# A change to a kernel

A Trainium2 kernel in Tile for eight cores. Each change is traced through the code before it is run; then its result is given, and at the end why.

## The inputs

From the reference program:

~~~python
D_MODEL = 1024
BATCH = 1
SEQ = 1024
DEPTH = 1
GRID_W = 64
D_CONV = 512
CONV_WIDTH = 31
N_HEADS = 8
HEAD_DIM = 64
D_ATTN = N_HEADS * HEAD_DIM
WIN_H_MAX = 8
WIN_W = 16
N_EXPERTS = 64
TOP_K = 8
N_GROUPS = 8
TOPK_GROUPS = 4
D_EXPERT = 256
D_SHARED = 256
ROUTE_SCALE = 2.5
DISPATCH_BLOCK = 128
EPS = 1e-6
SPLITS = (D_CONV, 2 * D_CONV, 2 * D_CONV + D_ATTN, 2 * D_CONV + 2 * D_ATTN,
          2 * D_CONV + 3 * D_ATTN, 2 * D_CONV + 3 * D_ATTN + D_MODEL)
D_IN = 2 * D_CONV + 3 * D_ATTN + 2 * D_MODEL
kernel_name = 'hybrid_conformer_natten_moe_block'
_drawn_inputs = setup_float32
def setup_float32(seed: int = 0) -> dict:
    key = jax.random.key(0)
    ks = jax.random.split(key, 24)
    L = DEPTH
    f32 = jnp.float32
    def nrm(k, shape, scale):
        return jax.random.normal(k, shape, f32) * scale
    return {
        'x': nrm(ks[0], (BATCH, SEQ, D_MODEL), 1.0),
        'norm_mix_g': 1.0 + nrm(ks[1], (L, D_MODEL), 0.02),
        'w_in': nrm(ks[2], (L, D_MODEL, D_IN), D_MODEL ** -0.5),
        'q_norm_g': 1.0 + nrm(ks[3], (L, HEAD_DIM), 0.02),
        'k_norm_g': 1.0 + nrm(ks[4], (L, HEAD_DIM), 0.02),
        'rpb': nrm(ks[5], (L, N_HEADS, 2 * WIN_H_MAX - 1, 2 * WIN_W - 1), 0.5),
        'conv_dw_w': nrm(ks[6], (L, CONV_WIDTH, 1, D_CONV), CONV_WIDTH ** -0.5),
        'conv_dw_b': nrm(ks[7], (L, D_CONV), 0.02),
        'conv_ln_g': 1.0 + nrm(ks[8], (L, D_CONV), 0.02),
        'conv_ln_b': nrm(ks[9], (L, D_CONV), 0.02),
        'w_conv_out': nrm(ks[10], (L, D_CONV, D_MODEL), D_CONV ** -0.5),
        'w_attn_out': nrm(ks[11], (L, D_ATTN, D_MODEL), D_ATTN ** -0.5),
        'w_o': nrm(ks[12], (L, D_MODEL, D_MODEL), D_MODEL ** -0.5),
        'norm_ffn_g': 1.0 + nrm(ks[13], (L, D_MODEL), 0.02),
        'w_router': nrm(ks[14], (L, D_MODEL, N_EXPERTS), D_MODEL ** -0.5),
        'router_bias': nrm(ks[15], (L, N_EXPERTS), 0.01),
        'w_exp_gate': nrm(ks[16], (L, N_EXPERTS, D_MODEL, D_EXPERT), D_MODEL ** -0.5),
        'w_exp_up': nrm(ks[17], (L, N_EXPERTS, D_MODEL, D_EXPERT), D_MODEL ** -0.5),
        'w_exp_down': nrm(ks[18], (L, N_EXPERTS, D_EXPERT, D_MODEL), D_EXPERT ** -0.5),
        'w_sh_gate': nrm(ks[19], (L, D_MODEL, D_SHARED), D_MODEL ** -0.5),
        'w_sh_up': nrm(ks[20], (L, D_MODEL, D_SHARED), D_MODEL ** -0.5),
        'w_sh_down': nrm(ks[21], (L, D_SHARED, D_MODEL), D_SHARED ** -0.5),
    }
def setup_float32(seed=0):
    import zlib
    import numpy as np
    out = dict(_drawn_inputs(seed))
    spreads = {}
    factors = {'q_norm_g': 2.783, 'k_norm_g': 2.877}
    for name, (base, spread) in spreads.items():
        noise = np.random.default_rng([zlib.crc32(name.encode()), seed]).standard_normal(out[name].shape)
        drawn = base * np.exp(spread * noise) if base else spread * noise
        out[name] = __import__('jax').numpy.asarray(drawn.astype(out[name].dtype))
    for name, factor in factors.items():
        out[name] = (out[name] * factor).astype(out[name].dtype)
    return out
def setup_inputs():
    return {k: jnp.asarray(v).astype(jnp.bfloat16) for k, v in setup_float32(0).items()}
~~~

## The kernel

This version passes the check below. Parts that the changes do not touch are left out, as marked.

~~~python
import numpy as np
import ml_dtypes
from concourse import bass, mybir
from concourse.replica_groups import get_cc_xor_peer_info
BF = mybir.dt.bfloat16
F16 = mybir.dt.float16
F32 = mybir.dt.float32
ALU = mybir.AluOpType
ACTF = mybir.ActivationFunctionType
AX = mybir.AxisListType
EPS = 1e-6
BIG = 1e30
C8 = ("core_a", "core_b", "hbm")
GROUP = [list(range(8))]
CAP = 32
# ... lines 16 to 25 left out
def kernel(tc, ins, outs):
    nc = tc.nc
    bf16np, f16np = ml_dtypes.bfloat16, np.float16
    ld = nc.sync.dma_start
    mm = nc.tensor.matmul
    V, A, G = nc.vector, nc.scalar, nc.gpsimd
    def after(inst, earlier):
# ... lines 33 to 39 stand in the diff
            after(i, flow[-DEPTH])
        flow.append(i)
        return i
    def bulk_rows(dst, src, step=128):
        k = src.shape[0] // 128
        q = step // 128
# ... lines 46 to 71 stand in the diff
            return ps.tile(shape, dt, name=name, tag="b2", bufs=2)
        xo = pp.tile([128, 1024], BF, name="xo")
        ld(out=xo[:], in_=ins["x"][0])
        gmb = pp.tile([128, 1024], BF, name="gmb")
        ld(out=gmb[:], in_=ins["norm_mix_g"][0:1, :].to_broadcast([128, 1024]))
        lda = nc.scalar.dma_start
        def const(arr, dt, name):
            t = pp.tile(list(arr.shape), dt, name=name)
            src = nc.inline_tensor(arr, name=name + "_c")
            lda(out=t[:], in_=src[:, :])
            return t
# ... lines 83 to 93 stand in the diff
        wca = pp.tile([128, 8, 1024], BF, name="wca")
        wcv, wat = wca[:, 0:4], wca[:, 4:8]
        wo = pp.tile([128, 8, 1024], BF, name="wo")
        wsg = pp.tile([128, 8, 512], BF, name="wsg")
        wsd = pp.tile([128, 2, 1024], BF, name="wsd")
        wrt = pp.tile([128, 8, 64], BF, name="wrt")
        NPRE = 5
        weg = [pp.tile([128, 8, 512], BF, name=f"weg{e}") for e in range(NPRE)]
        wed = [pp.tile([128, 2, 1024], BF, name=f"wed{e}") for e in range(NPRE)]
# ... lines 103 to 105 left out
        ctr = pp.tile([128, 8, 64], F16, name="ctr")
        atr = pp.tile([128, 8, 64], F16, name="atr")
        gr = pp.tile([128, 8, 256], F16, name="gr")
        z = pp.tile([128, 512], F16, name="z")
        zt = pp.tile([128, 512], F16, name="zt")
        zs = pp.tile([128, 512], F16, name="zs")
        cat = pp.tile([128, 8, 128], F16, name="cat")
        lnst = pp.tile([128, 16], F32, name="lnst")
        with tc.manual_schedule(engines={mybir.EngineType.PE, mybir.EngineType.DVE, mybir.EngineType.Activation}):
            with tc.sbuf_pool(name="p1", bufs=1) as p1:
                wi = p1.tile([128, 8, 576], BF, name="wi")
                win = ins["w_in"][0].rearrange("(k p) f -> p k f", p=128)
# ... lines 118 to 126 stand in the diff
                inside = (cols[None, :] >= cs[:, None]) & (cols[None, :] < cs[:, None] + 16)
                msk = np.where(np.concatenate([inside, inside], 0), 0.0, BIG).astype(bf16np)
# ... lines 129 to 141 stand in the diff
                V.tensor_tensor(out=rs[:], in0=ss[:, 0:1], in1=ss[:, 1:2], op=ALU.add)
                V.tensor_scalar(rs[:], rs[:], 1.0 / 1024, EPS, op0=ALU.mult, op1=ALU.add)
                G.tensor_tensor(out=rs[:], in0=rs[:], in1=expo[:, 0:1], op=ALU.pow)
                hts, htos = [], []
                for i in range(2):
# ... lines 147 to 155 left out
                    hts.append(p1.tile([128, 8, 4, 128], F16, name=f"ht{i}"))
                hd = [t[:].rearrange("p r k t -> p r (k t)") for t in hts]
                with tc.collective(replica_groups=GROUP, shared_outs=hd, sems=2, stream="A") as cc:
                    incs = []
                    for i in range(2):
                        incs.append(cc.remote_dma_broadcast_einops(hd[i], htos[i][:], remote_sem=cc.sems[i],
                                                                   repeat="R p f -> S p R f"))
                    trig = cc.last_trigger
                    for i in range(2):
                        cc.wait_inc(cc.sems[i], incs[i], acquire=[hd[i]])
                def hcol(k, lo, hi):
                    return hts[k // 4][:, lo:hi, k % 4, :]
                flow.append(trig)
                flow.extend([trig] * (DEPTH - 1))
                for h in range(2):
                    src = bass.AP(rpd, (1 - h) * 160 + 16, [[1, 64], [160, 14], [1, 64]])
                    bulk(out=braw[h * 64:(h + 1) * 64], in_=src)
                qg = p1.tile([64, 2], BF, name="qg")
                ld(out=qg[:, 0:1], in_=ins["q_norm_g"][0].unsqueeze(1))
                ld(out=qg[:, 1:2], in_=ins["k_norm_g"][0].unsqueeze(1))
                dwb0 = p1.tile([128, 1], BF, name="dwb0")
                for i in range(2):
# ... lines 178 to 183 stand in the diff
                V.memset(wtab[:], 0.0)
                for lo, p, j0, k0, n in ((0, 0, 1, 1, 15), (0, 1, 1, 0, 16), (64, 0, 0, 0, 16), (64, 1, 1, 1, 15)):
                    V.tensor_scalar(wtab[lo:lo + 64, j0:j0 + n, p], wps[lo:lo + 64, bass.ds(k0, n, step=2)], 0.5, None, op0=ALU.mult)
                diag = p1.tile([128, 17, 2, 64], F16, name="diag")
# ... lines 188 to 203 left out
                bulk_rows(wsg[:, :, 0:256], ins["w_sh_gate"][0], 512)
                bulk_rows(wsg[:, :, 256:512], ins["w_sh_up"][0], 512)
                bulk_rows(wsd, ins["w_sh_down"][0])
                def load_expert(e):
# ... lines 208 to 215 stand in the diff
                qT = p1.tile([64, 1024], F16, name="qT")
# ... lines 217 to 262 stand in the diff
                                    in0=qkf[:, sl, :].rearrange("p a (b d) -> p (a b) d", d=64),
                                    in1=qrs[:, pr * 4:pr * 4 + 4].unsqueeze(2).to_broadcast([128, 4, 64]), op=ALU.mult)
                def transpose_qk(pr):
                    tps = b1([128, 2, 128], F16, "tps")
                    for i in range(2):
                        nc.tensor.transpose(tps[:, i, :], qn[:, pr * 2 + i, :], id16)
# ... lines 269 to 287 stand in the diff
                blk = {}
                def rows(b):
                    if b < 2:
                        return 0, 8, bt[:, 6 - 2 * b:14 - 2 * b, :]
# ... lines 292 to 294 left out
                def att_scores(b):
                    r0, nr, bias = rows(b)
                    n = nr * 64
                    sps = b2([128, 1024], F32, "sps")
                    mm(sps[:, 0:512], lhsT=qT[:, b * 128:(b + 1) * 128], rhs=kT[:, r0 * 64:r0 * 64 + 512], start=True, stop=True)
                    if nr == 9:
                        mm(sps[:, 512:576], lhsT=qT[:, b * 128:(b + 1) * 128], rhs=kT[:, r0 * 64 + 512:r0 * 64 + 576], start=True, stop=True)
                    sm = p1.tile([128, 576], F32, name="sm", bufs=2)
                    mn = p1.tile([128, 1], F32, name="mn", bufs=2)
                    V.tensor_tensor_reduce(out=sm[:, 0:n], in0=sps[:, 0:n], in1=bias.rearrange("p a b -> p (a b)"), scale=1.0, scalar=3e38,
                                           op0=ALU.add, op1=ALU.min, accum_out=mn[:])
                    pe = p1.tile([128, 576], F16, name="pe", bufs=3)
                    sume = p1.tile([128, 1], F32, name="sume", bufs=3)
                    A.activation(pe[:, 0:n], sm[:, 0:n], ACTF.Exp, scale=-1.0, bias=mn[:], accum_out=sume[:])
                    blk[b] = (pe, sume)
# ... lines 310 to 336 left out
                def gate_steps(n):
                    for m, h, k in gates[:n]:
                        if k == 0:
                            gtile[0] = b1([128, 512], F32, "gps")
                        gps = gtile[0]
                        mm(gps[:], lhsT=wi[:, k, 320 + m * 128:448 + m * 128], rhs=hcol(k, h * 4, h * 4 + 4),
                           start=k == 0, stop=k == 7)
# ... lines 344 to 391 stand in the diff
                for t in (wca, wo):
                    weg.append(t[:, 0:4].rearrange("p a (b f) -> p (a b) f", b=2))
                    wed.append(t[:, 4:6])
                ycs = []
                for hf in range(2):
                    yc = b1([128, 4, 128], F32, "yc")
                    for j in range(4):
                        c0 = (hf * 4 + j) * 128
# ... lines 400 to 412 left out
                mT = p2.tile([128, 8, 128], F16, name="mT")
                for hf in range(2):
                    ya = b1([128, 4, 128], F32, "ya")
                    for j in range(4):
                        c0 = (hf * 4 + j) * 128
                        for k in range(4):
                            mm(ya[:, j, :], lhsT=wat[:, k, c0:c0 + 128], rhs=cat[:, 4 + k, :], start=k == 0, stop=k == 3)
                    t2 = p2.tile([128, 4, 128], F16, name="t2", bufs=2)
                    V.scalar_tensor_tensor(out=t2[:], in0=gr[:, hf * 4:hf * 4 + 4, 128:256], scalar=1.0, in1=ya[:], op0=ALU.add, op1=ALU.mult)
                    V.tensor_tensor(out=mT[:, hf * 4:hf * 4 + 4, :], in0=t1s[hf][:], in1=t2[:], op=ALU.add)
# ... lines 423 to 438 stand in the diff
                    for k in range(4):
                        nc.tensor.transpose(h2p[:, k, :], x2g[:, n * 512 + k * 128:n * 512 + (k + 1) * 128], id16)
                    A.copy(h2T[:, n * 4:n * 4 + 4], h2p[:])
                s1 = p2.tile([128, 1], F32, name="s1")
                V.tensor_tensor(out=s1[:], in0=ss2[:, 0:1], in1=ss2[:, 1:2], op=ALU.add)
                V.tensor_scalar(s1[:], s1[:], 1.0 / 1024, EPS, op0=ALU.mult, op1=ALU.add)
                r2 = p2.tile([128, 1], F32, name="r2")
# ... lines 446 to 453 stand in the diff
                sps2 = b2([128, 512], F32, "sps2")
                for k in range(8):
                    mm(sps2[:], lhsT=h2T[:, k, :], rhs=wsg[:, k, :], start=k == 0, stop=k == 7)
                sc = p2.tile([128, 64], F32, name="sc")
                A.activation(sc[:], lps[:], ACTF.Exp, scale=nr2[:])
                h2 = p2.tile([128, 1024], F16, name="h2")
                V.tensor_scalar(h2[:], x2g[:], r2[:], None, op0=ALU.mult)
                V.tensor_scalar(sc[:], sc[:], 1.0, None, op0=ALU.add)
                V.reciprocal(sc[:], sc[:])
                bs = p2.tile([128, 64], F32, name="bs")
                V.tensor_tensor(out=bs[:], in0=sc[:], in1=rbb[:], op=ALU.add)
                m8 = p2.tile([128, 8, 8], F32, name="m8")
# ... lines 466 to 471 left out
                V.tensor_scalar(gs[:], gs[:], g8[:, 3:4], None, op0=ALU.is_ge)
                V.tensor_scalar(gs[:], gs[:], 1.0, BIG, op0=ALU.subtract, op1=ALU.mult)
                V.tensor_tensor(out=bs[:].rearrange("p (g e) -> p g e", g=8), in0=bs[:].rearrange("p (g e) -> p g e", g=8),
                                in1=gs[:].unsqueeze(2).to_broadcast([128, 8, 8]), op=ALU.add)
# ... lines 476 to 481 stand in the diff
                V.reciprocal(wsum[:], wsum[:])
                wt16 = p2.tile([128, 64], F16, name="wt16")
                V.tensor_scalar(wt16[:], wt[:], wsum[:], 1.25, op0=ALU.mult, op1=ALU.mult)
                hr2 = p2.tile([128, 2], F32, name="hr2")
                V.tensor_scalar(hr2[:, 0:1], r2[:], 0.5, None, op0=ALU.mult)
                V.tensor_tensor(out=hr2[:, 1:2], in0=hr2[:, 0:1], in1=r2[:], op=ALU.mult)
# ... lines 488 to 608 stand in the diff
~~~

## The check

Each version is built for the chip and then run in the instruction-level simulator with its race detector on. The run must end, and the outputs must be finite and agree with the reference within bounds. A version can fail by a data race, a semaphore race, a deadlock, NaN or inf, wrong values, a read of memory that it has not written, or a refusal by the build. The simulator fills memory that was never written with NaN and refuses most reads of bytes that still belong to an earlier tile. Tile gives a tile its slot at its first write; tiles of one tag take their slots in the order in which the code first writes them, while other ready work may be reordered; a deadlock over slots is found when the kernel is built. The race detector takes semaphore waits and drains, with what follows from them, as order. Queue order serves between TensorE's matmuls and transposes, except in the row-tile case below; on another engine it does not order a compute instruction's write after an earlier compute instruction's read, whatever the distance. It also counts as data races, when nothing orders them, two engines on one PSUM bank and 32-partition quadrant, reads included; two matmuls from different row tiles of one tiling mode into one bank and quadrant; and two Pool instructions in which different Q7 cores both read or both write the same 16 partitions, the cores being counted from each operand's start partition. A wait on an engine's compute instruction covers its earlier compute instructions. Most reads of SBUF or PSUM bytes last written under another tensor's name are refused, padding included.

## Change 1, to the kernel above

~~~diff
--- before.py
+++ after.py
@@ -33,7 +33,7 @@
         tc.add_manual_dep(inst.ins, earlier.ins.name,
                           mybir.DependencyInfo(mybir.DependencyClass.Sync, mybir.DependencyReason.DATA), reason="order")
     flow = []
-    DEPTH = 4
+    DEPTH = 3
     def bulk(out, in_):
         i = ld(out=out, in_=in_)
         if len(flow) >= DEPTH:
@@ -46,26 +46,33 @@
         v = src.rearrange("(k p) f -> p k f", p=128)
         for i in range(0, k, q):
             bulk(dst[:, i:i + q], v[:, i:i + q])
+    def hold(trigger):
+        flow.extend([trigger] * DEPTH)
     def exchange(dst, src, stream, **pat):
         with tc.collective(replica_groups=GROUP, shared_outs=[dst], sems=1, stream=stream) as cc:
             inc = cc.remote_dma_broadcast_einops(dst, src, remote_sem=cc.sems[0], **pat)
             cc.wait_inc(cc.sems[0], inc, acquire=[dst])
-    def gather(dst, src, stream):
-        with tc.collective(replica_groups=GROUP, shared_outs=[dst], sems=1, stream=stream) as cc:
+            return cc.last_trigger
+    def gather(dsts, srcs, stream):
+        with tc.collective(replica_groups=GROUP, shared_outs=dsts, sems=len(dsts), stream=stream) as cc:
             for arm in tc.SwitchCoreId([mybir.EngineType.Pool], n=128):
                 rank = arm.logical % 8
                 if rank:
                     peer = get_cc_xor_peer_info(arm.logical, rank, node_id_4=arm.node_id_4)
-                    cc.remote_dma(dst[:, rank], src, remote_sem=cc.sems[0], pid=peer.peer_pid,
-                                  routing_id=peer.peer_routing_id, dma_engine_mask=peer.peer_dma_mask)
+                    for dst, src, sem in zip(dsts, srcs, cc.sems):
+                        cc.remote_dma(dst[:, rank], src, remote_sem=sem, pid=peer.peer_pid,
+                                      routing_id=peer.peer_routing_id, dma_engine_mask=peer.peer_dma_mask)
                 else:
-                    cc.wait_entry_barrier(synchronizes=[dst])
+                    cc.wait_entry_barrier(synchronizes=dsts)
                     total = 0
                     for r in range(1, 8):
                         peer = get_cc_xor_peer_info(arm.logical + r, r, node_id_4=arm.node_id_4)
                         total += bin(peer.peer_dma_mask).count("1")
-                    cc.wait_inc(cc.sems[0], total, acquire=[dst])
-    with tc.sbuf_pool(name="persist", bufs=1) as pp, tc.psum_pool(name="psum", bufs=1) as ps:
+                    for dst, sem in zip(dsts, cc.sems):
+                        cc.wait_inc(sem, total, acquire=[dst])
+    with tc.sbuf_pool(name="persist", bufs=1) as pp:
+        psa_pool = tc.psum_pool(name="psa", bufs=1)
+        ps = psa_pool.__enter__()
         def b1(shape, dt, name):
             return ps.tile(shape, dt, name=name, tag="b1", bufs=4)
         def b2(shape, dt, name):
@@ -83,11 +90,6 @@
         c16 = const(np.concatenate([np.eye(128), np.tile(np.eye(64), (2, 1)), np.triu(np.ones((128, 128)), 1),
                                     np.tile(np.arange(1, CAP + 1), (128, 1))], 1).astype(f16np), F16, "c16")
         id16, i2, tri, iot = c16[:, 0:128], c16[:, 128:192], c16[:, 192:320], c16[:, 320:320 + CAP]
-        rpd = nc.dram_tensor("rpd", [15, 160], BF)
-        zz = nc.inline_tensor(np.zeros((15, 160), bf16np), name="zz_c")
-        lda(out=rpd[:, 0:64], in_=zz[:, 0:64])
-        lda(out=rpd[:, 95:160], in_=zz[:, 95:160])
-        lda(out=rpd[:, 64:95], in_=ins["rpb"][0, 0])
         pid = nc.sync.partition_id()
         expo = pp.tile([128, 8], F32, name="expo")
         V.memset(expo[:], -0.5)
@@ -118,9 +120,6 @@
                 def wcols(parts):
                     return [ld(out=wi[:, :, off:off + width], in_=win[:, :, bass.ds(pid * width + base, width)])
                             for off, base, width in parts]
-                dww = p1.tile([31, 2, 64], BF, name="dww")
-                for i in range(2):
-                    lda(out=dww[:, i, :], in_=ins["conv_dw_w"][0, :, 0, :])
                 wcols(((0, 1024, 64), (64, 1536, 64), (128, 2048, 64), (192, 0, 64), (256, 512, 64)))
                 cols = np.arange(64)
                 cs = np.clip(cols - 8, 0, 48)
@@ -129,13 +128,21 @@
                 flip = np.zeros((128, 128), np.float32)
                 for i in range(64):
                     flip[63 - i, i] = flip[127 - i, 64 + i] = -1.0
-                cbf = const(np.concatenate([msk.astype(np.float32), flip, np.eye(128)[:, 0:32]], 1).astype(bf16np), BF, "cbf")
-                mask, flt, idb = cbf[:, 0:64], cbf[:, 64:192], cbf[:, 192:224]
                 braw = p1.tile([128, 14, 64], BF, name="braw")
                 junk = p1.tile([128, 512], F16, name="junk")
                 junkv = p1.tile([128, 512], BF, name="junkv")
                 ss = p1.tile([128, 2], F32, name="ss")
                 A.activation(junk[:], xo[:, 0:512], ACTF.Square, accum_out=ss[:, 0:1])
+                dww = p1.tile([31, 2, 64], BF, name="dww")
+                for i in range(2):
+                    lda(out=dww[:, i, :], in_=ins["conv_dw_w"][0, :, 0, :])
+                cbf = const(np.concatenate([msk.astype(np.float32), flip, np.eye(128)[:, 0:32]], 1).astype(bf16np), BF, "cbf")
+                mask, flt, idb = cbf[:, 0:64], cbf[:, 64:192], cbf[:, 192:224]
+                rpd = nc.dram_tensor("rpd", [15, 160], BF)
+                zz = nc.inline_tensor(np.zeros((15, 160), bf16np), name="zz_c")
+                lda(out=rpd[:, 0:64], in_=zz[:, 0:64])
+                lda(out=rpd[:, 95:160], in_=zz[:, 95:160])
+                lda(out=rpd[:, 64:95], in_=ins["rpb"][0, 0])
                 V.tensor_tensor_reduce(out=junkv[:], in0=xo[:, 512:1024], in1=xo[:, 512:1024], scale=1.0, scalar=0.0,
                                        op0=ALU.mult, op1=ALU.add, accum_out=ss[:, 1:2])
                 rs = p1.tile([128, 1], F32, name="rs")
@@ -178,6 +185,10 @@
                     ld(out=dwb0[i * 64:(i + 1) * 64, :], in_=ins["conv_dw_b"][0].unsqueeze(1))
                 qgf = p1.tile([64, 1], F32, name="qgf")
                 dwb = p1.tile([128, 1], F32, name="dwb")
+                def warm(n, ptile):
+                    for _ in range(n):
+                        mm(ptile[:, 0:512], lhsT=id16, rhs=xo[:, 0:512], start=True, stop=True)
+                warm(7, b2([128, 512], F32, "warm"))
                 wps = b1([128, 31], F32, "wps")
                 mm(wps[:], lhsT=dww[:].rearrange("p a b -> p (a b)"), rhs=idb[0:31, 0:31], start=True, stop=True)
                 wtab = p1.tile([128, 17, 2], F16, name="wtab")
@@ -208,8 +219,7 @@
                     bulk_rows(weg[e][:, :, 0:256], ins["w_exp_gate"][0, e], 512)
                     bulk_rows(weg[e][:, :, 256:512], ins["w_exp_up"][0, e], 512)
                     bulk_rows(wed[e], ins["w_exp_down"][0, e])
-                for e in range(NPRE):
-                    load_expert(e)
+                load_expert(0)
                 qkf = p1.tile([128, 8, 128], F32, name="qkf")
                 qn = p1.tile([128, 8, 128], F16, name="qn")
                 vt = p1.tile([128, 8, 64], F16, name="vt")
@@ -217,46 +227,40 @@
                 kT = p1.tile([64, 1024], F16, name="kT")
                 qss = p1.tile([128, 16], F32, name="qss")
                 qrs = p1.tile([128, 16], F32, name="qrs")
+                aps = [b2([128, 512], F32, f"aps{h}") for h in range(2)]
                 qps = [b1([128, 2, 192], F32, f"qps{pr}") for pr in range(4)]
                 for kh in range(2):
+                    for h in range(2):
+                        for k in range(kh * 4, kh * 4 + 4):
+                            mm(aps[h][:], lhsT=wi[:, k, 192:320], rhs=hcol(k, h * 4, h * 4 + 4), start=k == 0, stop=k == 7)
                     for pr in range(4):
                         for i in range(2):
                             for k in range(kh * 4, kh * 4 + 4):
                                 t = pr * 2 + i
                                 mm(qps[pr][:, i, :], lhsT=hcol(k, t, t + 1), rhs=wi[:, k, 0:192],
                                    start=(k == 0 and i == 0), stop=(k == 7 and i == 1), skip_group_check=True)
-                sqs = []
+                u = p1.tile([128, 528], F16, name="u")
+                V.memset(u[:, 0:8], 0.0)
+                V.memset(u[:, 520:528], 0.0)
+                for h in range(2):
+                    th = p1.tile([64, 512], F16, name="th", bufs=2)
+                    A.activation(th[:], aps[h][64:128], ACTF.Tanh, scale=0.5)
+                    for p in range(2):
+                        V.scalar_tensor_tensor(out=u[p * 64:(p + 1) * 64, 8 + h * 256:264 + h * 256],
+                                               in0=th[:, bass.ds(p, 256, step=2)], scalar=1.0,
+                                               in1=aps[h][0:64, bass.ds(p, 256, step=2)], op0=ALU.add, op1=ALU.mult)
+                jq = p1.tile([128, 64], F32, name="jq")
                 for pr in range(4):
                     sl = slice(pr * 2, pr * 2 + 2)
                     A.copy(qkf[:, sl, :], qps[pr][:, :, 0:128])
-                    V.tensor_copy(vt[:, sl, :], qps[pr][:, :, 128:192])
-                    sq = p1.tile([128, 256], F32, name="sq", bufs=4)
-                    G.tensor_tensor(out=sq[:], in0=qkf[:, sl, :], in1=qkf[:, sl, :], op=ALU.mult)
-                    sqs.append(sq)
-                for pr in range(4):
+                    A.copy(vt[:, sl, :], qps[pr][:, :, 128:192])
+                    for i in range(4):
+                        v64 = qkf[:, pr * 2 + i // 2, (i % 2) * 64:(i % 2) * 64 + 64]
+                        V.tensor_tensor_reduce(out=jq[:], in0=v64, in1=v64, scale=1.0, scalar=0.0, op0=ALU.mult, op1=ALU.add,
+                                               accum_out=qss[:, pr * 4 + i:pr * 4 + i + 1])
                     s4 = slice(pr * 4, pr * 4 + 4)
-                    V.tensor_reduce(qss[:, s4], sqs[pr][:].rearrange("p (a d) -> p a d", d=64), axis=AX.X, op=ALU.add)
                     V.tensor_scalar(qss[:, s4], qss[:, s4], 1.0 / 64, EPS, op0=ALU.mult, op1=ALU.add)
                     G.tensor_tensor(out=qrs[:, s4], in0=qss[:, s4], in1=expo[:, 0:4], op=ALU.pow)
-                aps = b2([128, 2, 512], F32, "aps")
-                for h in range(2):
-                    for k in range(8):
-                        mm(aps[:, h, :], lhsT=wi[:, k, 192:320], rhs=hcol(k, h * 4, h * 4 + 4), start=k == 0, stop=k == 7)
-                bt = p1.tile([128, 14, 64], BF, name="bt")
-                for hf in range(2):
-                    fps = b1([128, 7, 64], F32, "fps")
-                    mm(fps[:], lhsT=flt, rhs=braw[:, hf * 7:hf * 7 + 7, :], start=True, stop=True)
-                    V.tensor_tensor(out=bt[:, hf * 7:hf * 7 + 7, :], in0=fps[:],
-                                    in1=mask.unsqueeze(1).to_broadcast([128, 7, 64]), op=ALU.add)
-                bi = p1.tile([128, 9, 64], BF, name="bi")
-                V.tensor_copy(bi[:], bt[:, 2:11, :])
-                V.memset(bi[0:64, 8, :], BIG)
-                V.memset(bi[64:128, 0, :], BIG)
-                V.scalar_tensor_tensor(out=qgf[:], in0=qg[:, 0:1], scalar=-0.125, in1=qg[:, 1:2], op0=ALU.mult, op1=ALU.mult)
-                V.tensor_copy(dwb[:], dwb0[:])
-                u = p1.tile([128, 528], F16, name="u")
-                V.memset(u[:, 0:8], 0.0)
-                V.memset(u[:, 520:528], 0.0)
                 def norm_qk(pr):
                     sl = slice(pr * 2, pr * 2 + 2)
                     V.tensor_tensor(out=qn[:, sl, :].rearrange("p a (b d) -> p (a b) d", d=64),
@@ -269,19 +273,30 @@
                     cl = slice(pr * 256, pr * 256 + 256)
                     A.activation(qT[:, cl], tps[0:64].rearrange("p a b -> p (a b)"), ACTF.Copy, scale=qgf[:])
                     V.tensor_copy(kT[:, cl], tps[64:128].rearrange("p a b -> p (a b)"))
-                def gated(h):
-                    th = p1.tile([64, 512], F16, name="th", bufs=2)
-                    A.activation(th[:], aps[64:128, h, :], ACTF.Tanh, scale=0.5)
-                    for p in range(2):
-                        V.scalar_tensor_tensor(out=u[p * 64:(p + 1) * 64, 8 + h * 256:264 + h * 256],
-                                               in0=th[:, bass.ds(p, 256, step=2)], scalar=1.0,
-                                               in1=aps[0:64, h, bass.ds(p, 256, step=2)], op0=ALU.add, op1=ALU.mult)
-                for pr in range(4):
-                    norm_qk(pr)
+                V.scalar_tensor_tensor(out=qgf[:], in0=qg[:, 0:1], scalar=-0.125, in1=qg[:, 1:2], op0=ALU.mult, op1=ALU.mult)
+                V.tensor_copy(dwb[:], dwb0[:])
+                bt = p1.tile([128, 14, 64], BF, name="bt")
+                for hf in range(2):
+                    fps = b1([128, 7, 64], F32, "fps")
+                    mm(fps[:], lhsT=flt, rhs=braw[:, hf * 7:hf * 7 + 7, :], start=True, stop=True)
+                    V.tensor_tensor(out=bt[:, hf * 7:hf * 7 + 7, :], in0=fps[:],
+                                    in1=mask.unsqueeze(1).to_broadcast([128, 7, 64]), op=ALU.add)
+                bi = p1.tile([128, 9, 64], BF, name="bi")
+                G.tensor_copy(bi[:], bt[:, 2:11, :])
+                G.memset(bi[0:64, 8, :], BIG)
+                G.memset(bi[64:128, 0, :], BIG)
+                norm_qk(0)
+                norm_qk(1)
+                cps = b2([128, 512], F32, "cps")
+                def conv(lo, hi):
+                    for j in range(lo, hi):
+                        mm(cps[:], lhsT=diag[:, j].rearrange("p q c -> p (q c)"), rhs=u[:, j:j + 512], start=j == 0, stop=j == 16)
+                conv(0, 9)
                 transpose_qk(0)
                 transpose_qk(1)
-                gated(0)
-                gated(1)
+                norm_qk(2)
+                norm_qk(3)
+                conv(9, 17)
                 transpose_qk(2)
                 transpose_qk(3)
                 oa = p1.tile([128, 8, 64], F16, name="oa")
@@ -344,48 +359,48 @@
                         if k == 7:
                             A.activation(gt[:, h * 4:(h + 1) * 4, m, :], gps[:].rearrange("p (a b) -> p a b", a=4), ACTF.Tanh, scale=0.5)
                     del gates[:n]
-                att_scores(0)
-                att_scores(1)
-                cps = b1([128, 512], F32, "cps")
-                for j in range(17):
-                    mm(cps[:], lhsT=diag[:, j].rearrange("p q c -> p (q c)"), rhs=u[:, j:j + 512], start=j == 0, stop=j == 16)
                 cv = p1.tile([64, 1024], F16, name="cv")
                 A.activation(cv[:, bass.ds(0, 512, step=2)], cps[0:64], ACTF.Identity, bias=dwb[0:64])
                 V.tensor_scalar(cv[:, bass.ds(1, 512, step=2)], cps[64:128], dwb[64:128], None, op0=ALU.add)
+                att_scores(0)
+                gate_steps(4)
+                ctp = b1([128, 8, 64], F16, "ctp")
+                for j in range(8):
+                    nc.tensor.transpose(ctp[:, j, :], cv[:, j * 128:(j + 1) * 128], id16[0:64, 0:64])
+                ct = p1.tile([128, 8, 64], F16, name="ct")
+                V.tensor_copy(ct[:], ctp[:])
+                exchange(ctr[:], ct[:], "A", rearrange="R p S f -> S p R f")
+                att_scores(1)
+                gate_steps(4)
+                c2 = ctr[:].rearrange("p r f -> p (r f)")
                 for b in range(8):
                     att_transpose(b)
                     if b + 2 < 8:
                         att_scores(b + 2)
-                    gate_steps(5)
-                    if b == 0:
-                        ctp = b1([128, 8, 64], F16, "ctp")
-                        for j in range(8):
-                            nc.tensor.transpose(ctp[:, j, :], cv[:, j * 128:(j + 1) * 128], id16[0:64, 0:64])
-                        ct = p1.tile([128, 8, 64], F16, name="ct")
-                        V.tensor_copy(ct[:], ctp[:])
-                        exchange(ctr[:], ct[:], "A", rearrange="R p S f -> S p R f")
+                    gate_steps(4)
                     att_out(b)
-                    if b == 3:
+                    if b == 2:
                         V.tensor_scalar(lnr[:], lnb[:], 0.5, None, op0=ALU.mult)
-                        c2 = ctr[:].rearrange("p r f -> p (r f)")
                         V.bn_stats(lnst[:, 0:6], c2)
                         V.bn_aggr(lnst[:, 8:10], lnst[:, 0:6])
                         V.tensor_scalar(lnst[:, 10:11], lnst[:, 9:10], EPS, None, op0=ALU.add)
                         G.tensor_tensor(out=lnst[:, 11:12], in0=lnst[:, 10:11], in1=expo[:, 0:1], op=ALU.pow)
-                    if b == 4:
+                    if b == 3:
                         V.tensor_scalar(z[:], c2, lnst[:, 8:9], lnst[:, 11:12], op0=ALU.subtract, op1=ALU.mult)
                         V.tensor_tensor(out=z[:], in0=z[:], in1=lnr[:, 0], op=ALU.mult)
                         V.tensor_tensor(out=z[:], in0=z[:], in1=lnr[:, 1], op=ALU.add)
                         A.activation(zt[:], z[:], ACTF.Tanh)
+                    if b == 4:
+                        V.scalar_tensor_tensor(out=zs[:], in0=zt[:], scalar=1.0, in1=z[:], op0=ALU.add, op1=ALU.mult)
                     if b == 5:
-                        V.scalar_tensor_tensor(out=zs[:], in0=zt[:], scalar=1.0, in1=z[:], op0=ALU.add, op1=ALU.mult)
-                    if b == 6:
                         exchange(gr[:], gt[:].rearrange("p s m t -> p s (m t)"), "C", rearrange="R p S f -> S p R f")
                         p4 = b1([128, 4, 128], F16, "p4")
                         for k in range(4):
                             nc.tensor.transpose(p4[:, k, :], zs[:, k * 128:(k + 1) * 128], id16)
                         V.tensor_copy(cat[:, 0:4, :], p4[:])
-                exchange(atr[:], oa[:], "B", rearrange="R p S f -> S p R f")
+                hold(exchange(atr[:], oa[:], "B", rearrange="R p S f -> S p R f"))
+                for e in range(1, NPRE):
+                    load_expert(e)
             with tc.sbuf_pool(name="p2", bufs=1, reuse_waits="tile") as p2:
                 weg.append(p2.tile([128, 8, 512], BF, name="weg5"))
                 wed.append(p2.tile([128, 2, 1024], BF, name="wed5"))
@@ -423,16 +438,16 @@
                 x2 = p2.tile([128, 1024], F32, name="x2")
                 x2g = p2.tile([128, 1024], F16, name="x2g")
                 h2T = p2.tile([128, 8, 128], F16, name="h2T")
-                xps = b2([128, 2, 512], F32, "xps")
+                xps = [b2([128, 512], F32, f"xps{n}") for n in range(2)]
                 ss2 = p2.tile([128, 2], F32, name="ss2")
                 junk2 = p2.tile([128, 512], F16, name="junk2")
                 for jh in range(2):
                     for n in range(2):
                         for j in range(jh * 4, jh * 4 + 4):
-                            mm(xps[:, n, :], lhsT=mT[:, j, :], rhs=wo[:, j, n * 512:(n + 1) * 512], start=j == 0, stop=j == 7)
+                            mm(xps[n][:], lhsT=mT[:, j, :], rhs=wo[:, j, n * 512:(n + 1) * 512], start=j == 0, stop=j == 7)
                 for n in range(2):
                     hs = slice(n * 512, (n + 1) * 512)
-                    V.scalar_tensor_tensor(out=x2[:, hs], in0=xps[:, n, :], scalar=0.5, in1=xo[:, hs], op0=ALU.mult, op1=ALU.add)
+                    V.scalar_tensor_tensor(out=x2[:, hs], in0=xps[n][:], scalar=0.5, in1=xo[:, hs], op0=ALU.mult, op1=ALU.add)
                     A.activation(junk2[:], x2[:, hs], ACTF.Square, accum_out=ss2[:, n:n + 1])
                     V.tensor_tensor(out=x2g[:, hs], in0=x2[:, hs], in1=gfb[:, hs], op=ALU.mult)
                     h2p = b1([128, 4, 128], F16, "h2p")
@@ -446,8 +461,7 @@
                 G.tensor_tensor(out=r2[:], in0=s1[:], in1=expo[:, 0:1], op=ALU.pow)
                 nr2 = p2.tile([128, 1], F32, name="nr2")
                 V.tensor_scalar(nr2[:], r2[:], -1.0, None, op0=ALU.mult)
-                for e in range(NPRE, 8):
-                    load_expert(e)
+                load_expert(NPRE)
                 lps = b1([128, 64], F32, "lps")
                 for k in range(8):
                     mm(lps[:], lhsT=h2T[:, k, :], rhs=wrt[:, k, :], start=k == 0, stop=k == 7)
@@ -476,6 +490,94 @@
                 V.max(out=g8[:], in_=bs[:])
                 sel = p2.tile([128, 64], F16, name="sel")
                 V.tensor_scalar(sel[:], bs[:], g8[:, 7:8], None, op0=ALU.is_ge)
+                pos = b1([128, 64], F32, "pos")
+                mm(pos[:], lhsT=tri, rhs=sel[:], start=True, stop=True)
+                pm1 = p2.tile([128, 64], F16, name="pm1")
+                V.scalar_tensor_tensor(out=pm1[:], in0=pos[:], scalar=1.0, in1=sel[:], op0=ALU.add, op1=ALU.mult)
+                psa_pool.__exit__(None, None, None)
+                psb_pool = tc.psum_pool(name="psb", bufs=1, reuse_waits="tile")
+                ps2 = psb_pool.__enter__()
+                def bm(shape, dt, name):
+                    return ps2.tile(shape, dt, name=name, tag="m", bufs=6)
+                acc = [ps2.tile([128, 512], F32, name=f"acc{n}") for n in range(2)]
+                pm3 = pm1[:].rearrange("p (s e) -> p s e", s=8)
+                state, ohs = {}, {}
+                def onehot(e):
+                    oh = p2.tile([128, 8, CAP], F16, name="oh", bufs=3)
+                    V.tensor_tensor(out=oh[:], in0=iot.unsqueeze(1).to_broadcast([128, 8, CAP]),
+                                    in1=pm3[:, :, e:e + 1].to_broadcast([128, 8, CAP]), op=ALU.is_equal)
+                    ohs[e] = oh
+                def dispatch(e):
+                    oh = ohs[e]
+                    xs = p2.tile([128, 8, 8, CAP], F16, name="xs", bufs=2)
+                    for k2 in range(4):
+                        xp = bm([128, 2, 256], F32, "xp")
+                        for i in range(2):
+                            k = k2 * 2 + i
+                            mm(xp[:, i, :], lhsT=h2[:, k * 128:(k + 1) * 128], rhs=oh[:].rearrange("p s a -> p (s a)"), start=True, stop=True)
+                        dst = xs[:, :, k2 * 2:k2 * 2 + 2, :].rearrange("p s k a -> p k s a")
+                        src = xp[:].rearrange("p k (s a) -> p k s a", s=8)
+                        if k2 % 2 == 0:
+                            A.copy(dst, src)
+                        else:
+                            V.tensor_copy(dst, src)
+                    xr = p2.tile([128, 8, 8, CAP], F16, name="xr", bufs=2)
+                    t = exchange(xr[:].rearrange("p r k a -> p r (k a)"), xs[:].rearrange("p s k a -> p s (k a)"), "A",
+                                 rearrange="R p S f -> S p R f")
+                    state[e] = [xr]
+                    return t
+                def weigh(e):
+                    woh = p2.tile([128, 8, CAP], F16, name="woh", bufs=2)
+                    V.tensor_tensor(out=woh[:], in0=ohs[e][:], in1=wt3[:, :, e:e + 1].to_broadcast([128, 8, CAP]), op=ALU.mult)
+                    wps2 = bm([128, 2, 128], F16, "wps2")
+                    for b in range(2):
+                        nc.tensor.transpose(wps2[:, b, :], woh[:].rearrange("p s (a b) -> p b (s a)", b=2)[:, b, :], id16)
+                    woT = p2.tile([128, 2, 128], F16, name="woT", bufs=3)
+                    A.copy(woT[:], wps2[:])
+                    state[e].append(woT)
+                def expert_up(e):
+                    xr = state[e][0]
+                    gp = bm([128, 2, 256], F32, "gp")
+                    up = bm([128, 2, 256], F32, "up")
+                    for f in range(2):
+                        for k in range(8):
+                            mm(gp[:, f, :], lhsT=weg[e][:, k, f * 128:(f + 1) * 128], rhs=xr[:, :, k, :], start=k == 0, stop=k == 7)
+                    for f in range(2):
+                        for k in range(8):
+                            mm(up[:, f, :], lhsT=weg[e][:, k, 256 + f * 128:384 + f * 128], rhs=xr[:, :, k, :], start=k == 0, stop=k == 7)
+                    th = p2.tile([128, 2, 256], F16, name="eth", bufs=2)
+                    A.activation(th[:], gp[:], ACTF.Tanh, scale=0.5)
+                    sg = p2.tile([128, 2, 256], F32, name="esg", bufs=2)
+                    V.scalar_tensor_tensor(out=sg[:], in0=th[:], scalar=1.0, in1=gp[:], op0=ALU.add, op1=ALU.mult)
+                    ac = p2.tile([128, 2, 8, CAP], F16, name="eac", bufs=2)
+                    V.tensor_tensor(out=ac[:].rearrange("p f s a -> p f (s a)"), in0=sg[:], in1=up[:], op=ALU.mult)
+                    state[e].append(ac)
+                def expert_down(e):
+                    ac = state[e][1]
+                    av = ac[:].rearrange("p f s (a b) -> p f b (s a)", b=2)
+                    y = p2.tile([128, 2, 1024], F16, name="y", bufs=2)
+                    yr = p2.tile([128, 2, 1024], F16, name="yr", bufs=2)
+                    for b in range(2):
+                        for n in range(2):
+                            yp = bm([128, 512], F32, "yp")
+                            for f in range(2):
+                                mm(yp[:], lhsT=av[:, f, b, :], rhs=wed[e][:, f, n * 512:(n + 1) * 512], start=f == 0, stop=f == 1)
+                            if n == 0:
+                                A.copy(y[:, b, 0:512], yp[:])
+                            else:
+                                V.tensor_copy(y[:, b, 512:1024], yp[:])
+                        if e == 7:
+                            exchange(yr[:, b, :], y[:, b, :], "BA"[b], rearrange="R (S a) f -> S (R a) f")
+                    if e < 7:
+                        exchange(yr[:], y[:], "B", rearrange="R (S a) b f -> S (R a) b f")
+                    state[e].append(yr)
+                def combine(e, n, b, lo, hi):
+                    woT, yr = state[e][2], state[e][3]
+                    mm(acc[n][:, lo:hi], lhsT=woT[:, b, :], rhs=yr[:, b, n * 512 + lo:n * 512 + hi], start=False,
+                       stop=e == 7 and b == 1, skip_group_check=True)
+                onehot(0)
+                onehot(1)
+                dispatch(0)
                 wsum = p2.tile([128, 1], F32, name="wsum")
                 wt = p2.tile([128, 64], F32, name="wt")
                 V.scalar_tensor_tensor(out=wt[:], in0=sel[:], scalar=1.0, in1=sc[:], op0=ALU.mult, op1=ALU.mult, accum_out=wsum[:])
@@ -488,121 +590,51 @@
                 sth = p2.tile([128, 256], F16, name="sth")
                 A.activation(sth[:], sps2[:, 0:256], ACTF.Tanh, scale=hr2[:, 0:1])
                 sg = p2.tile([128, 256], F32, name="sg")
-                pos = b1([128, 64], F32, "pos")
-                mm(pos[:], lhsT=tri, rhs=sel[:], start=True, stop=True)
-                pm1 = p2.tile([128, 64], F16, name="pm1")
-                V.scalar_tensor_tensor(out=pm1[:], in0=pos[:], scalar=1.0, in1=sel[:], op0=ALU.add, op1=ALU.mult)
-                pm3 = pm1[:].rearrange("p (s e) -> p s e", s=8)
                 wt3 = wt16[:].rearrange("p (s e) -> p s e", s=8)
-                state = {}
-                ohs = {}
-                def onehot(e):
-                    oh = p2.tile([128, 8, CAP], F16, name="oh", bufs=3)
-                    V.tensor_tensor(out=oh[:], in0=iot.unsqueeze(1).to_broadcast([128, 8, CAP]),
-                                    in1=pm3[:, :, e:e + 1].to_broadcast([128, 8, CAP]), op=ALU.is_equal)
-                    woh = p2.tile([128, 8, CAP], F16, name="woh", bufs=3)
-                    V.tensor_tensor(out=woh[:], in0=oh[:], in1=wt3[:, :, e:e + 1].to_broadcast([128, 8, CAP]), op=ALU.mult)
-                    ohs[e] = (oh, woh)
-                def dispatch(e):
-                    oh, woh = ohs[e]
-                    xs = p2.tile([128, 8, 8, CAP], F16, name="xs", bufs=2)
-                    for k2 in range(4):
-                        xp = b1([128, 2, 256], F32, "xp")
-                        for i in range(2):
-                            k = k2 * 2 + i
-                            mm(xp[:, i, :], lhsT=h2[:, k * 128:(k + 1) * 128], rhs=oh[:].rearrange("p s a -> p (s a)"), start=True, stop=True)
-                        dst = xs[:, :, k2 * 2:k2 * 2 + 2, :].rearrange("p s k a -> p k s a")
-                        src = xp[:].rearrange("p k (s a) -> p k s a", s=8)
-                        if k2 % 2 == 0:
-                            A.copy(dst, src)
-                        else:
-                            V.tensor_copy(dst, src)
-                    wps2 = b1([128, 2, 128], F16, "wps2")
-                    for b in range(2):
-                        nc.tensor.transpose(wps2[:, b, :], woh[:].rearrange("p s (a b) -> p b (s a)", b=2)[:, b, :], id16)
-                    woT = p2.tile([128, 2, 128], F16, name="woT", bufs=4)
-                    V.tensor_copy(woT[:], wps2[:])
-                    xr = p2.tile([128, 8, 8, CAP], F16, name="xr", bufs=2)
-                    exchange(xr[:].rearrange("p r k a -> p r (k a)"), xs[:].rearrange("p s k a -> p s (k a)"), "A",
-                             rearrange="R p S f -> S p R f")
-                    state[e] = (xr, woT)
-                def expert(e):
-                    xr, woT = state[e]
-                    gp = b1([128, 2, 256], F32, "gp")
-                    up = b1([128, 2, 256], F32, "up")
-                    for f in range(2):
-                        for k in range(8):
-                            mm(gp[:, f, :], lhsT=weg[e][:, k, f * 128:(f + 1) * 128], rhs=xr[:, :, k, :], start=k == 0, stop=k == 7)
-                    for f in range(2):
-                        for k in range(8):
-                            mm(up[:, f, :], lhsT=weg[e][:, k, 256 + f * 128:384 + f * 128], rhs=xr[:, :, k, :], start=k == 0, stop=k == 7)
-                    th = p2.tile([128, 2, 256], F16, name="eth", bufs=2)
-                    A.activation(th[:], gp[:], ACTF.Tanh, scale=0.5)
-                    sg = p2.tile([128, 2, 256], F32, name="esg", bufs=2)
-                    V.scalar_tensor_tensor(out=sg[:], in0=th[:], scalar=1.0, in1=gp[:], op0=ALU.add, op1=ALU.mult)
-                    ac = p2.tile([128, 2, 8, CAP], F16, name="eac", bufs=2)
-                    V.tensor_tensor(out=ac[:].rearrange("p f s a -> p f (s a)"), in0=sg[:], in1=up[:], op=ALU.mult)
-                    state[e] = (ac, woT)
-                def expert_down(e):
-                    ac, woT = state[e]
-                    y = p2.tile([128, 2, 1024], F16, name="y", bufs=2)
-                    for b in range(2):
-                        yps = [b2([128, 1024], F32, "yp")] if b == 0 else [b1([128, 512], F32, "yq"), b1([128, 512], F32, "yq")]
-                        for n in range(2):
-                            o = yps[0][:, n * 512:(n + 1) * 512] if b == 0 else yps[n][:]
-                            for f in range(2):
-                                mm(o, lhsT=ac[:].rearrange("p f s (a b) -> p f b (s a)", b=2)[:, f, b, :],
-                                   rhs=wed[e][:, f, n * 512:(n + 1) * 512], start=f == 0, stop=f == 1)
-                            if b == 1:
-                                V.tensor_copy(y[:, 1, n * 512:(n + 1) * 512], o)
-                        if b == 0:
-                            A.copy(y[:, 0, :], yps[0][:])
-                    yr = p2.tile([128, 2, 1024], F16, name="yr", bufs=2)
-                    exchange(yr[:], y[:], "B", rearrange="R (S a) b f -> S (R a) b f")
-                    state[e] = (yr, woT)
-                def combine(e):
-                    yr, woT = state[e]
-                    for b in range(2):
-                        for n in range(2):
-                            mm(acc[:, n, :], lhsT=woT[:, b, :], rhs=yr[:, b, n * 512:(n + 1) * 512], start=False,
-                               stop=(e == 7 and b == 1), skip_group_check=True)
-                onehot(0)
-                dispatch(0)
-                onehot(1)
+                trig = dispatch(1)
+                onehot(2)
+                hold(trig)
+                for e in range(NPRE + 1, 8):
+                    load_expert(e)
                 V.scalar_tensor_tensor(out=sg[:], in0=sth[:], scalar=1.0, in1=sps2[:, 0:256], op0=ALU.add, op1=ALU.mult)
                 sact = p2.tile([128, 256], F16, name="sact")
                 V.scalar_tensor_tensor(out=sact[:], in0=sg[:], scalar=hr2[:, 1:2], in1=sps2[:, 256:512], op0=ALU.mult, op1=ALU.mult)
-                stp = b1([128, 2, 128], F16, "stp")
+                stp = bm([128, 2, 128], F16, "stp")
                 for f in range(2):
                     nc.tensor.transpose(stp[:, f, :], sact[:, f * 128:(f + 1) * 128], id16)
                 sT = p2.tile([128, 2, 128], F16, name="sT")
                 V.tensor_copy(sT[:], stp[:])
-                acc = b2([128, 2, 512], F32, "acc")
                 for f in range(2):
                     for n in range(2):
-                        mm(acc[:, n, :], lhsT=sT[:, f, :], rhs=wsd[:, f, n * 512:(n + 1) * 512], start=f == 0, stop=False,
+                        mm(acc[n][:], lhsT=sT[:, f, :], rhs=wsd[:, f, n * 512:(n + 1) * 512], start=f == 0, stop=False,
                            skip_group_check=True)
-                dispatch(1)
-                onehot(2)
                 for e in range(8):
-                    expert(e)
+                    expert_up(e)
                     if e + 2 < 8:
                         dispatch(e + 2)
+                    weigh(e)
                     expert_down(e)
                     if e + 3 < 8:
                         onehot(e + 3)
                     if e >= 1:
-                        combine(e - 1)
-                yr, woT = state[7]
-                out16 = p2.tile([128, 2, 512], BF, name="out16")
-                oalls = [wca, wo]
+                        for n in range(2):
+                            for b in range(2):
+                                combine(e - 1, n, b, 0, 512)
+                wps3 = bm([128, 512], F32, "wps3")
+                warm(5, wps3)
+                outp = [p2.tile([128, 256], BF, name=f"outp{q}") for q in range(4)]
                 od = outs[0][0].rearrange("(r p) f -> p r f", p=128)
                 for n in range(2):
                     for b in range(2):
-                        mm(acc[:, n, :], lhsT=woT[:, b, :], rhs=yr[:, b, n * 512:(n + 1) * 512], start=False, stop=b == 1,
-                           skip_group_check=True)
-                    V.tensor_tensor(out=out16[:, n], in0=acc[:, n, :], in1=x2[:, n * 512:(n + 1) * 512], op=ALU.add)
-                    ov = oalls[n][:, 0:4].rearrange("p a (b f) -> p (a b) f", b=2)
-                    gather(ov, out16[:, n], "A" if n else "C")
-                    ld(out=od[:, 0, n * 512:(n + 1) * 512], in_=out16[:, n])
-                    ld(out=od[:, 1:8, n * 512:(n + 1) * 512], in_=ov[:, 1:8])
+                        for q in range(2):
+                            combine(7, n, b, q * 256, q * 256 + 256)
+                    for q in range(2):
+                        c0 = n * 512 + q * 256
+                        V.tensor_tensor(out=outp[n * 2 + q][:], in0=acc[n][:, q * 256:q * 256 + 256], in1=x2[:, c0:c0 + 256], op=ALU.add)
+                dsts = [weg[q // 2][:].rearrange("p a f -> p (a f)")[:, (q % 2) * 2048:(q % 2) * 2048 + 2048].rearrange("p (r f) -> p r f", r=8)
+                        for q in range(4)]
+                gather(dsts, [o[:] for o in outp], "C")
+                for q in range(4):
+                    ld(out=od[:, 1:8, q * 256:(q + 1) * 256], in_=dsts[q][:, 1:8])
+                    ld(out=od[:, 0, q * 256:(q + 1) * 256], in_=outp[q][:])
+                psb_pool.__exit__(None, None, None)
~~~

### Trace

1. The diff in order.
- `DEPTH` goes from 4 to 3, and `hold` pushes a trigger `DEPTH` times onto `flow`.
- `exchange` returns `cc.last_trigger`; `gather` takes lists, with one semaphore per destination.
- The PSUM pool becomes `psa`, opened and closed by hand; `psb` follows it (tag `m`, 6 banks; `acc0` and `acc1`, 2 banks).
- The `rpd`, `dww` and `cbf` loads move behind the first `Square`.
- `warm(7)` uses a b2 tile; only expert 0 is loaded early.
- `aps` becomes two b2 tiles, the q/k squares move to DVE, and `bi` moves to Pool.
- `cps` moves from b1 to b2, `conv` is split, and the gate counts change.
- `xps` becomes two b2 tiles.
- The MoE functions use `m` tiles, expert 7's return is split by `b`, and the output is sent in four quarters through `weg[0:2]`.

2. Loads. `bulk` calls `after(i, flow[-DEPTH])`. After `hold`, three copies of the trigger stand at the end, so the next three loads wait on that trigger and later ones on loads behind it. Could the trigger need one of these loads? `hold(exchange(atr...))` needs `oa` only, and the loads held are experts 1 to 4, first used in `expert_up(1)`. `hold(trig)` of `dispatch(1)` needs `h2` and `oh`; experts 6 and 7 are loaded after it, into `wca` and `wo`, whose matmul readers precede. `weg` order is 0–4, then weg5, then `wca`, `wo`: indices 5, 6, 7 match `load_expert(NPRE)` and `range(NPRE + 1, 8)`. No cycle.

3. `rpd`. Its three writes still precede `src = bass.AP(rpd, ...)` in the code, as DRAM accesses of one tensor. `cbf` is written before the `wps` matmul reads `idb`. The readers come later in every case.

4. b2 slots, 2 banks each. Visible first writes: warm, aps0, aps1, cps, sps 0–7, xps0, xps1, sps2. aps1 needs warm's slot: nothing reads warm, so its last matmul frees it. cps needs aps0 freed: the tanh and both products of h=0 precede on ACT and DVE, and `conv` itself reads `u` from both halves. att_scores(1) needs cps freed, and `cv` is written by ACT and DVE before it. sps2 needs xps0 freed by the x2 update. Each release stands earlier in program order than the wait.

5. b1, 4 slots. `wps` is read by `wtab` before the qps tiles. fps0 waits for qps0, released by `A.copy(qkf...)` and `A.copy(vt...)`, which depend on PE work already issued. tps tiles follow fps. The matmul of `warm` takes F16 weights and a BF moving operand; the printed `mm(gps...)` has that mixture too, with the sides exchanged.

6. Gates. wi columns 320 to 575 give m=2, h=2, k=8: 32 steps. Now 4 + 4 before the loop, and 4 per block. At b=5 the count is 8 + 24 = 32, so `gt` is complete when `exchange(gr[:], gt[:]...)` stands there. Block 5 is the exact limit, and it is met. `ctr` is read at b=2, after its exchange acquires it; `z` at 3, `zs` at 4, `p4` at 5.

7. q/k sums. `qss[:, pr * 4 + i]` takes the q and k blocks in the order `qkf[:, pr*2 + i//2, (i%2)*64...]`, the order in which `norm_qk` reads `qrs`. `qgf` and `dwb` are written before `transpose_qk(0)` and `cv`.

8. Pool on `bi`. `G.tensor_copy(bi[:]...)` writes partitions 64–79 by core 4; `G.memset(bi[64:128, 0, :])` starts at 64, so core 0 is counted there. Does something order them? The bytes overlap, so Tile sees a write after a write and has to make it a semaphore wait; the Trainium skill says that consecutive Pool instructions are no barrier between cores, so queue order would not do. A wait on the copy covers the earlier Pool `pow` writes too. The two memsets are disjoint in partitions. DVE reads `bi` afterwards for the middle blocks, which orders later Pool work through DVE.

9. PSUM change of pool. `psa_pool.__exit__` stands before the reads of `sps2` in `sth`, `sg` and `sact`. Can psb overwrite sps2? `reuse_waits="tile"` makes a psb tile wait for the old tile in its bytes, and a release depends on all accessors. Then can that wait close a cycle? `dispatch(0)` and `dispatch(1)` write eight `xp` tiles through six `m` slots, and DVE copies of them precede `sact` in manual order. If sps2's bank lies under an `m` slot, xp waits for `sact`, which waits behind the xp copies: a deadlock. If it lies under `acc0` or `acc1`, acc is first written after `stp`, which follows `sact`: no cycle.

10. Which banks? By the visible count, sps2 is the thirteenth further b2 allocation (warm 1, aps 2, cps 1, sps 8, xps 2 come to 14 before it), so it takes b2 slot 0, one bank of it. `acc = [ps2.tile(...)...]` is called before any `bm`. If pool regions follow the order of first calls, acc holds banks 0 and 1; sps2 is there if b2 was laid first in psa. The tiles of left-out lines 147 to 155 and the order of layout decide this, and the printed lines do not show them. The suspicion stays open, unproved.

11. MoE lists. `state[e]` becomes [xr], then ac from `expert_up`, woT from `weigh`, yr from `expert_down`: `state[e][1]` is ac, `[2]` woT, `[3]` yr. `oh` has 3 slots: onehot(3) comes after weigh(0), the last reader of oh 0. xr and xs: dispatch(e+2) follows expert_up(e). woT with 3 slots: combine(e-1) runs in trip e. yr 7 takes the slot of yr 5, combined in trip 6.

12. `m` tiles in a trip: gp, up, four xp, wps2, four yp. wps2 waits for gp, whose readers `th` and `sg` come before. Nothing waits on a later instruction. `wps3` has no reader.

13. acc. The shared expert gives `start=f == 0` to each bank, then all use `start=False`. For the last expert, combine writes 256-column parts for both b before DVE reads acc[n]; meanwhile PE writes the other bank.

14. Output. 2048 elements hold 8×256, two per `weg` tile of 4096. Experts 0 and 1 have been read long before. Each quarter has its own semaphore and `wait_inc`; own rows come from `outp[q]`, peers from `dsts[q][:, 1:8]`. Expert 7's split `"R (S a) f -> S (R a) f"` is the unsplit pattern with b fixed.

15. Weighing. No certain fault was found. The riskiest access is sps2 after `psa` closes; `reuse_waits="tile"` with all accessors closes the overwrite, while a build deadlock remains possible through the unseen bank layout. The forecast is a pass, with deadlock as the main alternative.

Verdict before the run: it passes the check (chance of passing: 66 in 100).

### Result

The version deadlocked.

~~~text
concourse.bass_interp.DeadlockException: Deadlock detected!
Core 0, ins I-952, BassTilePoolBoundary (release boundary of pool psa) from kernel.py::497 deadlocked waiting for instruction I-1032, InstTensorScalarPtr from kernel.py::599 to complete in instruction I-952
Core 0, ins I-952, BassTilePoolBoundary (release boundary of pool psa) from kernel.py::497 deadlocked waiting for instruction I-1034, InstTensorScalarPtr from kernel.py::601 to complete in instruction I-952
Core 0, ins I-952, BassTilePoolBoundary (release boundary of pool psa) from kernel.py::497 deadlocked waiting for instruction I-994, InstActivation from kernel.py::591 to complete in instruction I-952
Core 0, ins I-952, BassTilePoolBoundary (release boundary of pool psa) from kernel.py::497 deadlocked waiting for instruction I-2523, BassTileRelease from test.py::544 to start in instruction I-952
Core 0, ins I-953, BassTilePoolBoundary (alloc boundary of pool psb) from kernel.py::499 deadlocked waiting for instruction I-952, BassTilePoolBoundary (release boundary of pool psa) from kernel.py::497 to start in instruction I-953
Core 0, ins I-964, InstMatmult from kernel.py::517 deadlocked waiting for instruction I-953, BassTilePoolBoundary (alloc boundary of pool psb) from kernel.py::499 to complete in instruction I-964
Core 0, ins I-965, InstMatmult from kernel.py::517 deadlocked waiting for instruction I-953, BassTilePoolBoundary (alloc boundary of pool psb) from kernel.py::499 to complete in instruction I-965
Core 0, ins I-965, InstMatmult from kernel.py::517 deadlocked waiting for instruction I-964, InstMatmult from kernel.py::517 to start in instruction I-965
Core 0, ins I-966, InstTensorCopy from kernel.py::
~~~

## Trying a fix

Step 9 comes near this fault but makes it turn on sps2's bank. The message shows a wait for the whole pool: psb's alloc boundary (I-953, line 499) waits for psa's release boundary (I-952, line 497). That waits for sps2's late readers: sth (I-994, line 591), sg (I-1032, line 599) and sact (I-1034, line 601), and for release I-2523, likely sps2's. The xp matmuls (I-964 and I-965, line 517) wait for psb. DVE's manual order puts dispatch's xp copies before sg and sact, which closes the cycle. The message is cut at I-966. The change closed psa above these readers. They must precede the exit; they need only sps2 and r2, so moving them costs no tile, unlike an SBUF copy. No other printed psa tile is read after the exit.

~~~diff
--- before.py
+++ after.py
@@ -495,4 +495,13 @@
                 pm1 = p2.tile([128, 64], F16, name="pm1")
                 V.scalar_tensor_tensor(out=pm1[:], in0=pos[:], scalar=1.0, in1=sel[:], op0=ALU.add, op1=ALU.mult)
+                hr2 = p2.tile([128, 2], F32, name="hr2")
+                V.tensor_scalar(hr2[:, 0:1], r2[:], 0.5, None, op0=ALU.mult)
+                V.tensor_tensor(out=hr2[:, 1:2], in0=hr2[:, 0:1], in1=r2[:], op=ALU.mult)
+                sth = p2.tile([128, 256], F16, name="sth")
+                A.activation(sth[:], sps2[:, 0:256], ACTF.Tanh, scale=hr2[:, 0:1])
+                sg = p2.tile([128, 256], F32, name="sg")
+                V.scalar_tensor_tensor(out=sg[:], in0=sth[:], scalar=1.0, in1=sps2[:, 0:256], op0=ALU.add, op1=ALU.mult)
+                sact = p2.tile([128, 256], F16, name="sact")
+                V.scalar_tensor_tensor(out=sact[:], in0=sg[:], scalar=hr2[:, 1:2], in1=sps2[:, 256:512], op0=ALU.mult, op1=ALU.mult)
                 psa_pool.__exit__(None, None, None)
                 psb_pool = tc.psum_pool(name="psb", bufs=1, reuse_waits="tile")
@@ -585,10 +594,4 @@
                 wt16 = p2.tile([128, 64], F16, name="wt16")
                 V.tensor_scalar(wt16[:], wt[:], wsum[:], 1.25, op0=ALU.mult, op1=ALU.mult)
-                hr2 = p2.tile([128, 2], F32, name="hr2")
-                V.tensor_scalar(hr2[:, 0:1], r2[:], 0.5, None, op0=ALU.mult)
-                V.tensor_tensor(out=hr2[:, 1:2], in0=hr2[:, 0:1], in1=r2[:], op=ALU.mult)
-                sth = p2.tile([128, 256], F16, name="sth")
-                A.activation(sth[:], sps2[:, 0:256], ACTF.Tanh, scale=hr2[:, 0:1])
-                sg = p2.tile([128, 256], F32, name="sg")
                 wt3 = wt16[:].rearrange("p (s e) -> p s e", s=8)
                 trig = dispatch(1)
@@ -597,7 +600,4 @@
                 for e in range(NPRE + 1, 8):
                     load_expert(e)
-                V.scalar_tensor_tensor(out=sg[:], in0=sth[:], scalar=1.0, in1=sps2[:, 0:256], op0=ALU.add, op1=ALU.mult)
-                sact = p2.tile([128, 256], F16, name="sact")
-                V.scalar_tensor_tensor(out=sact[:], in0=sg[:], scalar=hr2[:, 1:2], in1=sps2[:, 256:512], op0=ALU.mult, op1=ALU.mult)
                 stp = bm([128, 2, 128], F16, "stp")
                 for f in range(2):
~~~

Every printed reader of a psa tile now stands before line 497's exit, and none of them needs a psb tile, so the release boundary can complete and the xp matmuls can follow. The values are unchanged, and sact in SBUF waits for stp as before. No tile is added. The main risk is a second fault that the deadlock hid, in the reordered Pool work, the held loads or the last gather; a pass is more likely. Chance of passing: 77 in 100.

The patched version passed the check.

The run confirms that the cycle is gone with the three reads ahead of the exit; the patched version was not run on a chip. It does not show which release I-2523 was, which remains a guess. The patch cures the fault. It changes the order on the engines: `sg` and `sact` stood behind `dispatch(1)`, and now precede `dispatch(0)`. The forecast's "sact in SBUF waits for stp" holds only in the sense that the value is kept there until it is read: the `stp` transposes wait for `sact`, not the reverse.

## Why change 1 failed

As the message shows, the boundary that opens the new pool waits for the one that closes the old pool, and the latter for the accesses to the old pool's tile `sps2` that stand after the exit in the code.

`sth` closes the cycle as well: PE, DVE and Activation are in `tc.manual_schedule`, so it stands on Activation behind the `A.copy` of `xp` in `dispatch(0)`.

Before the change one PSUM pool stayed open throughout, so no boundary stood between the `xp` matmuls and the late reads.

On a chip. The build stops while the instructions are being ordered, so no program exists and nothing reaches a chip.

The trace in hindsight. Step 9 rested on the assumption that `reuse_waits="tile"` reduces the wait to tiles sharing bytes. Nothing printed supported that.

Step 10 then hung the verdict on whether `sps2` lies under `acc` or an `m` slot. The layout plays no part in the reported cycle, so the "no cycle" of step 9 for a bank under `acc0` or `acc1` was false too. Step 15 repeated the assumption as what closes the overwrite, and left the deadlock to the unseen bank layout alone.

The trace already had the three late reads and the `xp` copies ahead of `sact`; taking the wait as one on the whole of psa, whatever the banks, would have exposed the cycle. The patched version passed by moving those reads before the exit, with no change to the pools or their banks.

Step 10 also calls `sps2` "the thirteenth" b2 tile while counting 14 before it; by that count it is the fifteenth, though slot 0 stands.

To carry over. When a change closes one Tile pool and opens another in its place, list every access to the old pool's tiles after the exit, and check whether any waits, through its data or through its engine's order under a manual schedule, for work that needs a tile of the new pool. Do not count on `reuse_waits="tile"` on the new pool to narrow that wait to shared bytes.
